# Two-layer hybrid block with S5 scan, causal convolution and gated feed-forward network

A Trainium2 kernel in Tile, and a series of changes to it. Each change is traced through the code, then its result is given.

The kernel streams weight blocks by DMA, splits each into a high and a low F32R part on ScalarE and VectorE, and multiplies them on TensorE against activations split in the same way. While those blocks run, `tick` advances background generators: `s5` scans 32 state pairs through rotation tables kept in DRAM, and `tables` builds those tables. PSUM is shared by tag: "acc" has five one-bank slots, "two" has one slot of two banks and "one" has one slot of one bank. A budget in cost units decides at which tick a generator step is issued, and `u_ready` holds the scan back until its input has been evacuated. Tile orders every reader and writer, and a slot passes on when its earlier tile's accesses are done.

## The inputs

The reference program's inputs, by name, type and shape:

~~~text
x_prompt: float32 [1, 256, 2048]
x_sample: float32 [8, 4, 2048]
state_s5_re: float32 [2, 8, 64, 64]
state_s5_im: float32 [2, 8, 64, 64]
cache_conv: float32 [2, 8, 30, 1024]
cache_ffn_conv: float32 [2, 8, 2, 11264]
p_prompt: float32 [2, 1, 256, 256]
p_sample: float32 [2, 8, 4, 256]
w_in: float32 [2, 2048, 3072]
s5_lam_re: float32 [2, 64, 64]
s5_lam_im: float32 [2, 64, 64]
s5_log_dt: float32 [2, 64]
s5_b_re: float32 [2, 64, 64, 16]
s5_b_im: float32 [2, 64, 64, 16]
s5_c_re: float32 [2, 64, 16, 64]
s5_c_im: float32 [2, 64, 16, 64]
s5_d: float32 [2, 64, 16]
s5_w_glu: float32 [2, 1024, 1024]
conv_w: float32 [2, 31, 1024]
conv_b: float32 [2, 1024]
conv_ln_g: float32 [2, 1024]
conv_ln_b: float32 [2, 1024]
w_out: float32 [2, 2048, 2048]
ln1_g: float32 [2, 2048]
ln1_b: float32 [2, 2048]
ffn_w_up: float32 [2, 2048, 11264]
ffn_conv_w: float32 [2, 3, 11264]
ffn_conv_b: float32 [2, 11264]
ffn_w_down: float32 [2, 5632, 2048]
ln2_g: float32 [2, 2048]
ln2_b: float32 [2, 2048]
pe_w: float32 [2, 256, 2048]
pe_w_gate: float32 [2, 2048, 2048]
ln3_g: float32 [2, 2048]
ln3_b: float32 [2, 2048]
~~~

## The kernel

This version passes the check below. Parts that the changes do not touch are left out, as marked.

~~~python
from contextlib import ExitStack
import concourse.bass as bass
import concourse.tile as tile
from concourse import mybir
from concourse.masks import make_identity
F32 = mybir.dt.float32
F32R = mybir.dt.float32r
I32 = mybir.dt.int32
AF = mybir.ActivationFunctionType
OP = mybir.AluOpType
P = 128
DM = 2048
KD = DM // P
SEQ = 256
NB = 8
NT = 4
TOK = SEQ + NB * NT
DEPTH = 2
GROUPS = 64
ST = 64
CIN = 16
NPAIR = GROUPS // 2
S5C = 8
CVC = 8
CK = 31
FF = 44
FH = (15, 15, 14)
PEK = 2
EPS = 1e-5
ALPHA = (2.0 * DEPTH) ** 0.25
CW = 30 + SEQ + 1
CS = CK - 1 + NT + 1
CBW = CW + NB * CS
STW = CBW - 3
EW = 2 + SEQ + NB * 6
TG = TOK // 3
UB = 8
SB = 8
SPLIT_AHEAD = 2
RAW_BUFS = 4
SUB_BUFS = 5
LO_BUFS = 4
S5_RATE = 1400.0
TICK = 4
LOOK = 1
PRM = {}
_o = 0
# ... lines 48 to 52 left out
NPRM = _o
EPARTS = ((0, 1, 2), (3, 4, 5), (6, 7), (8, 9, 10), (11, 12, 13), (14, 15))
def _order(mat, ms, ks, g):
    ms, ks = list(ms), list(ks)
    out = [(mat, k, m) for k in ks for m in ms[:g]]
    for m in ms[g:]:
        out += [(mat, k, m) for k in ks]
    return out
def layer_phases():
    ph = [("u0", _order("w_in", range(4), range(KD), 4))]
    for j in range(CVC):
        ph.append((f"p{j}", _order("w_in", [8 + j, 16 + j], range(KD), 0)))
        if j == 4:
            ph.append(("u1", _order("w_in", [4, 5], range(KD), 0)))
    ph.append(("u2", _order("w_in", [6], range(KD), 0)))
    ph.append(("u3", _order("w_in", [7], range(KD), 0)))
    ph.append(("oc", _order("w_out", range(KD), range(8, 16), 4)))
    ph.append(("g", _order("s5_w_glu", range(8), range(8), 4)))
    ph.append(("os", _order("w_out", range(KD), range(8), 4)))
    for z, ms in enumerate(EPARTS[:3]):
        ph.append((f"e{z}", _order("pe_w", ms, range(PEK), 0)))
    j0 = 0
    for h, n in enumerate(FH):
        ms = [m for j in range(j0, j0 + n) for m in (j, FF + j)]
        ph.append((f"up{h}", _order("ffn_w_up", ms, range(KD), 4 if h == 0 else 0)))
        ks = list(range(j0, j0 + n))
        dn = [("ffn_w_down", k, m) for m in (0, 1) for k in ks[:-2]]
# ... lines 80 to 87 left out
PHASES = layer_phases()
NBLK = sum(len(b) for _, b in PHASES)
NUNIT = NBLK // UB
assert NUNIT * UB == NBLK
class Core:
    def __init__(self, tc, a, ctx):
        self.tc, self.nc, self.a, self.ctx = tc, tc.nc, a, ctx
        self.bg = []
        self.lz, self.lz_n = None, 0
        self.pos = 0
        self.next_dma = 0
        self.next_hi = 0
        self.next_lo = 0
        self.raw = {}
        self.sub = {}
        self.nblk = DEPTH * NBLK
    def stream_dma(self, upto):
        upto = min(upto, self.nblk // UB - 1)
        while self.next_dma <= upto:
            u = self.next_dma
            t = self.wp.tile([P, UB * P], F32, tag="wraw", name="wraw", bufs=RAW_BUFS)
            self.nc.sync.dma_start(t, self.a["wts"][u])
            self.raw[u] = t
            self.next_dma += 1
    def stream_hi(self, upto):
        upto = min(upto, self.nblk // SB - 1)
        while self.next_hi <= upto:
            s = self.next_hi
            self.stream_dma(s + 1)
            hi = self.wp.tile([P, SB * P], F32R, tag="whi", name="whi", bufs=SUB_BUFS)
            self.nc.scalar.activation(hi, self.raw[s], AF.Copy)
            self.sub[s] = [hi]
            self.next_hi += 1
    def stream_lo(self, upto):
        upto = min(upto, self.nblk // SB - 1)
        while self.next_lo <= upto:
            s = self.next_lo
            self.stream_hi(s)
            lo = self.wp.tile([P, SB * P], F32R, tag="wlo", name="wlo", bufs=LO_BUFS)
            self.nc.vector.tensor_tensor(lo, self.raw.pop(s), self.sub[s][0].bitcast(F32), OP.subtract)
            self.sub[s].append(lo)
            self.next_lo += 1
            self.stream_dma(s + RAW_BUFS)
    def next_block(self):
        s, o = divmod(self.pos, SB)
        if o == 0:
            self.stream_hi(s + SPLIT_AHEAD + 1)
            self.stream_lo(s + SPLIT_AHEAD)
            self.sub.pop(s - 1, None)
        if o % TICK == 0:
            self.tick()
        hi, lo = self.sub[s]
        self.pos += 1
        return hi[:, o * P:(o + 1) * P], lo[:, o * P:(o + 1) * P]
    def start(self, gen, rate):
        b = [gen, rate, 0.0]
        self.bg.append(b)
        return b
    def tick(self):
        for b in list(self.bg):
            b[2] = min(b[2] + b[1], 2 * b[1])
            while b[2] > 0 and self.step(b):
                pass
    def step(self, b):
        try:
            cost = next(b[0])
        except StopIteration:
            if b in self.bg:
                self.bg.remove(b)
            return False
        if cost is None:
            return False
        b[2] -= cost
        return True
    def finish(self, b):
        while b in self.bg:
            self.step(b)
    def pipeline(self, n, stages):
        last = max(d for d, _ in stages)
        for t in range(n + last):
            for d, f in stages:
                if 0 <= t - d < n:
                    f(t - d)
            if t >= last:
                yield
    def lazy(self, gen):
        self.lz, self.lz_n = gen, 0
    def need(self, k):
        while self.lz is not None and self.lz_n <= k + LOOK:
            try:
                next(self.lz)
                self.lz_n += 1
            except StopIteration:
                self.lz = None
    def acc_tile(self):
        return self.ps.tile([P, 512], F32, tag="acc", name="acc", bufs=5)
# ... lines 184 to 202 left out
    def ln_begin(self, n):
        return {"n": n, "i": 0}
    def ln_tile(self, tag, bufs=1):
        return self.lp.tile([P, TOK], F32, tag=tag, name=tag, bufs=bufs)
    def ln_banks(self, st, n):
        if st["n"] != DM:
            return [self.acc_tile() for _ in range(n)]
        t = self.ps.tile([P, 2, 512], F32, tag="two", name="lnp", bufs=1)
        return [t[:, i] for i in range(n)]
# ... lines 212 to 229 left out
    def ln_finish(self, st, fill=None, keep=False):
# ... lines 231 to 233 left out
        V = nc.vector
# ... lines 235 to 242 left out
        q, h, y, t = [self.lp.tile([TG, 3], F32, tag=f"ln_n{k}", name=f"ln_n{k}", bufs=1) for k in range(4)]
        yi = self.lp.tile([TG, 3], I32, tag="ln_ni", name="ln_ni", bufs=1)
# ... lines 245 to 256 left out
        dg = self.lp.tile([TG, 3, TG], F32, tag="ln_dg", name="ln_dg", bufs=1)
# ... lines 258 to 268 left out
    def ln_sub(self, st, v):
        nc = self.nc
        nc.vector.tensor_tensor(v, v, st["md"], OP.subtract)
    def ln_scale(self, st, v):
        t = self.ln_tile("ln_d", 2)
        self.nc.vector.tensor_tensor(t, v, st["r"], OP.mult)
        return t
    def split_hi(self, k, src, scale=1.0):
        self.nc.scalar.activation(self.xh[k], src, AF.Copy, scale=scale)
    def split_lo(self, k, src, scale=1.0):
        if scale == 1.0:
            self.nc.vector.tensor_tensor(self.xl[k], src, self.xh[k].bitcast(F32), OP.subtract)
        else:
            self.nc.vector.scalar_tensor_tensor(self.xl[k], src, scale, self.xh[k].bitcast(F32),
                                                op0=OP.mult, op1=OP.subtract)
    def split_x(self, k, src, scale=1.0):
        self.split_hi(k, src, scale)
        self.split_lo(k, src, scale)
    def xs(self, k):
        self.need(k)
        return self.xh[k], self.xl[k]
    def prm(self, name, i):
        if name in ("ln3_g", "ln3_b"):
            return self.ln3[:, self.layer, int(name == "ln3_b"), i:i + 1]
        o = PRM[name] + i
        return self.par[:, o:o + 1]
    def ln_layer(self, st, which, fill=None):
        nc = self.nc
        self.ln_finish(st, fill)
        gb = [(self.prm(f"ln{which}_g", m), self.prm(f"ln{which}_b", m)) for m in range(KD)]
        def norm(m):
            t = self.ln_scale(st, self.x32[m])
            g, b = gb[m]
            nc.scalar.activation(self.xh[m], t, AF.Identity, bias=b, scale=g)
            nc.scalar.activation(self.x32[m], t, AF.Identity, bias=b, scale=g)
        def low(m):
            nc.vector.tensor_tensor(self.xl[m], self.x32[m], self.xh[m].bitcast(F32), OP.subtract)
        self.lazy(self.pipeline(KD, ((0, lambda m: self.ln_sub(st, self.x32[m])), (1, norm), (3, low))))
    def setup(self, mp):
        nc, a = self.nc, self.a
        C = DEPTH * NPAIR
        V = nc.vector
        slots = []
        def slot():
            n = len(slots)
            t = mp.tile([P, 2 * TOK], F32, tag="sA" if n % 2 else "sB", name="su", bufs=5)
            slots.append(t)
            return t
        cur = [None, 9]
        def tl(w=C):
            k = -(-w // C)
            if cur[1] + k > 9:
                cur[0], cur[1] = slot(), 0
            o = cur[1] * C
            cur[1] += k
            return cur[0][:, o:o + w]
# ... lines 325 to 328 left out
        MG = 12582912.0
        def exp_parts(x, y, n, r, acc, si):
            V.tensor_scalar(y, x, -87.0, 88.0, op0=OP.max, op1=OP.min)
            V.tensor_scalar(n, y, 1.4426950408889634, MG, op0=OP.mult, op1=OP.add)
            V.tensor_scalar(n, n, -MG, None, op0=OP.add)
            V.scalar_tensor_tensor(r, n, -0.693145751953125, y, op0=OP.mult, op1=OP.add)
            V.scalar_tensor_tensor(r, n, -1.4286068203094172e-06, r, op0=OP.mult, op1=OP.add)
            V.tensor_scalar(acc, r, 1.0 / 40320.0, None, op0=OP.mult)
            for f in (5040.0, 720.0, 120.0, 24.0, 6.0, 2.0, 1.0):
                V.scalar_tensor_tensor(acc, acc, 1.0 / f, r, op0=OP.add, op1=OP.mult)
            V.tensor_scalar(si.bitcast(I32), n, 127.0, 8388608.0, op0=OP.add, op1=OP.mult)
            return acc, si
# ... lines 341 to 349 left out
        thr = mp.tile([P, C], F32R, tag="yw", name="thr", bufs=1)
# ... lines 351 to 369 left out
        V.tensor_tensor(em1, em1, s1, OP.add)
        yield 2000.0
        sn, sh, cm, cs = tl(), tl(), tl(), tl()
        nc.scalar.activation(sn, f, AF.Sin, scale=6.283185307179586)
        nc.scalar.activation(sh, f, AF.Sin, scale=3.141592653589793)
        V.scalar_tensor_tensor(cm, sh, -2.0, sh, op0=OP.mult, op1=OP.mult)
        V.tensor_scalar(cs, cm, 1.0, None, op0=OP.add)
        V.tensor_tensor(self.abr, self.mag, cs, OP.mult)
        V.tensor_tensor(self.abi, self.mag, sn, OP.mult)
        nr, den, qr, qi = tl(), tl(), tl(), tl()
        V.tensor_tensor(nr, em1, cs, OP.mult)
        V.tensor_tensor(nr, nr, cm, OP.add)
# ... lines 382 to 390 left out
        V.tensor_tensor(t1, nr, li, OP.mult)
        V.tensor_tensor(qi, qi, t1, OP.subtract)
        V.tensor_tensor(qi, qi, den, OP.mult)
        yield 2500.0
        tp = self.ps.tile([P, 512], F32, tag="one", name="tp", bufs=1)
        qt = mp.tile([C, 2, P], F32, tag="y5", name="qt", bufs=1)
        for i, q in enumerate((qr, qi)):
            nc.tensor.transpose(tp[:C, i * P:(i + 1) * P], q, self.ident)
        V.tensor_copy(qt, tp[:C, :2 * P].rearrange("p (i x) -> p i x", i=2))
        for i in range(2):
            nc.sync.dma_start(self.q_d[i], qt[:, i])
        assert len(slots) <= 5
        W = S5C * ST
        qg = mp.tile([8, 2, DEPTH, S5C, ST], F32, tag="stack", name="qg", bufs=1)
        for i in range(2):
            src = self.q_d[i].rearrange("(x y) z -> x (y z)", y=4)
            nc.sync.dma_start(qg[:, i].rearrange("g l c p -> g (l c) p"), src.rearrange("x (g p) -> g x p", g=8))
        for l in range(DEPTH):
            bt = [slot()[:, :W] for _ in range(2)]
            qbt = self.ps.tile([P, 2, 512], F32, tag="two", name="qb", bufs=1)
            qb = [qbt[:, i] for i in range(2)]
            for i in range(2):
                nc.sync.dma_start(bt[i], a["s5b"][l, i])
                nc.tensor.matmul(qb[i], self.repl, qg[:, i, l].rearrange("g c p -> g (c p)"), start=True, stop=True)
            bb = [slot()[:, :W] for _ in range(2)]
            w1 = slot()[:, :W]
            V.tensor_tensor(bb[0], qb[0], bt[0], OP.mult)
            V.tensor_tensor(w1, qb[1], bt[1], OP.mult)
            V.tensor_tensor(bb[0], bb[0], w1, OP.subtract)
            yield 1800.0
            V.tensor_tensor(bb[1], qb[0], bt[1], OP.mult)
            V.tensor_tensor(w1, qb[1], bt[0], OP.mult)
            V.tensor_tensor(bb[1], bb[1], w1, OP.add)
            yield 1800.0
            for i in range(2):
                for gs in range(2):
                    bm = slot()[:, :W]
                    V.tensor_scalar(bm, bb[i], self.mask2[:, gs:gs + 1], None, op0=OP.mult)
                    o = (2 * i + gs) * ST
                    nc.sync.dma_start(self.bm_d[l, :, :, o:o + ST].rearrange("c p x -> p c x"),
                                      bm.rearrange("p (c s) -> p c s", c=S5C))
            yield 1400.0
    def tables(self, l):
        nc = self.nc
        for i in range(NPAIR):
            col = l * NPAIR + i
            ph = self.tp.tile([P, TOK], I32, tag="ph", name="ph", bufs=1)
            pc = self.tp.tile([P, TOK], I32, tag="pc", name="pc", bufs=1)
            tb = self.tp.tile([P, 2, TOK], F32, tag="tb", name="tb", bufs=1)
            nc.gpsimd.tensor_tensor(ph, self.tix, self.fint[:, col:col + 1].to_broadcast([P, TOK]), OP.mult)
            nc.gpsimd.tensor_tensor(pc, ph, self.quart.to_broadcast([P, TOK]), OP.add)
            sc = 6.283185307179586 / 4294967296.0
            nc.scalar.activation(tb[:, 1], ph, AF.Sin, scale=sc)
            nc.scalar.activation(tb[:, 0], pc, AF.Sin, scale=sc)
            nc.sync.dma_start(self.tab_d[l, i], tb.rearrange("p a t -> p (a t)"))
            self.tabn[l] = i + 1
            yield 1400.0
    def s5(self, l, mp):
        nc, a = self.nc, self.a
        V, G = nc.vector, nc.gpsimd
        if l == 0:
            yield from self.setup(mp)
        tabs = self.tables(l)
        def tab_upto(i):
            while self.tabn[l] <= min(i, NPAIR - 1):
                next(tabs)
        tab_upto(1)
        fin = mp.tile([P, NPAIR, 2, 9], F32, name="fin", tag="fin")
        h0 = mp.tile([P, NPAIR, 2, NB], F32, name="h0", tag="stb", bufs=2)
        ah = fin[:, :, :, 0:NB]
        hw = mp.tile([P, NPAIR, NB], F32, name="hw", tag="y5")
        nc.sync.dma_start(h0, a["h0"][l])
        sl = slice(l * NPAIR, (l + 1) * NPAIR)
        shp = [P, NPAIR, NB]
        ar = self.abr[:, sl].rearrange("p (c o) -> p c o", o=1).to_broadcast(shp)
        ai = self.abi[:, sl].rearrange("p (c o) -> p c o", o=1).to_broadcast(shp)
        G.tensor_tensor(ah[:, :, 0], h0[:, :, 0], ar, OP.mult)
        G.tensor_tensor(hw, h0[:, :, 1], ai, OP.mult)
        G.tensor_tensor(ah[:, :, 0], ah[:, :, 0], hw, OP.subtract)
        G.tensor_tensor(ah[:, :, 1], h0[:, :, 1], ar, OP.mult)
        G.tensor_tensor(hw, h0[:, :, 0], ai, OP.mult)
        G.tensor_tensor(ah[:, :, 1], ah[:, :, 1], hw, OP.add)
        loads, bus = {}, {}
        def load(i):
            if i >= NPAIR:
                return
            c, q = divmod(i, 4)
            tab_upto(i + 3)
            tb = mp.tile([P, 2, TOK], F32, tag="stb", name="stb", bufs=2)
            nc.sync.dma_start(tb.rearrange("p a t -> p (a t)"), self.tab_d[l, i])
            nc.sync.dma_start(self.bpad[q][32 * q:32 * q + 32], self.bm_d[l, c, 32 * q:32 * q + 32])
            loads[i] = tb
        def decay(i):
            d0 = mp.tile([P, 2 * TOK], F32, tag="sd0", name="sd0", bufs=1)
            col = l * NPAIR + i
            nc.scalar.activation(d0.rearrange("p (r t) -> p r t", r=2),
                                 self.mask01.to_broadcast([P, 2, TOK]), AF.Copy, scale=self.mag[:, col:col + 1])
            return d0
        def inject(i):
            c, q = divmod(i, 4)
            bu = self.ps.tile([P, 2, 512], F32, tag="two", name="bu", bufs=1)
            for r in range(2):
                nc.tensor.matmul(bu[:, r, :TOK], self.bpad[q][:, r * P:(r + 1) * P], self.u32[c],
                                 start=True, stop=True)
            return bu
        def out_mat(c):
            ct = mp.tile([P, 3, P], F32, tag="sct", name="sct", bufs=1)
            nc.sync.dma_start(ct[:, 0:2], a["s5c"][l, c])
            return ct
        def out_neg(ct):
            nc.scalar.activation(ct[:, 2], ct[:, 0], AF.Copy, scale=-1.0)
            nc.scalar.activation(ct[:, 1], ct[:, 1], AF.Copy, scale=-1.0)
        def project(c, ct, hs):
            y = self.ps.tile([P, 512], F32, tag="one", name="y", bufs=1)
            for j, (w, s, r) in enumerate(((0, 1, 0), (1, 1, 1), (1, 0, 0), (2, 0, 1))):
                for z in range(4):
                    nc.tensor.matmul(y[32 * z:32 * z + 32, :TOK], ct[:, w, 32 * z:32 * z + 32],
                                     hs[z][s][:, r], start=(j == 0), stop=(j == 3),
                                     tile_position=(0, 32 * z))
            return y
        def gelu(c, y):
            u = self.u32[c]
            y5 = mp.tile([P, TOK], F32, tag="y5", name="y5", bufs=1)
            w = mp.tile([P, TOK], F32, tag="yw", name="yw", bufs=1)
            V.scalar_tensor_tensor(y5, u, self.prm("s5_d", c), y[:, :TOK], op0=OP.mult, op1=OP.add)
            nc.scalar.activation(w, y5, AF.Square)
            V.tensor_scalar(w, w, 0.044715, 1.0, op0=OP.mult, op1=OP.add)
            V.tensor_tensor(w, w, y5, OP.mult)
            nc.scalar.activation(w, w, AF.Tanh, scale=0.7978845608028654)
            V.scalar_tensor_tensor(u, w, 1.0, y5, op0=OP.add, op1=OP.mult)
            self.gdone.append(c)
        def last(t):
            return t[:, SEQ - 1:TOK:NT]
        load(0)
        load(1)
        d0 = decay(0)
        while 0 not in self.u_ready:
            yield None
        bu = inject(0)
        yield 100.0
        hs, prev = [], None
        for i in range(NPAIR):
            c, q = divmod(i, 4)
            tb = loads.pop(i)
            if q == 0:
                ct = out_mat(c) if prev is None else None
            shp = [P, 2, TOK]
            cosb = tb[:, 0:1].to_broadcast(shp)
            sinb = tb[:, 1:2].to_broadcast(shp)
            A = mp.tile(shp, F32, tag="sA", name="sA", bufs=5)
            B = mp.tile(shp, F32, tag="sB", name="sB", bufs=5)
            V.tensor_tensor(A, bu[:, :, :TOK], cosb, OP.mult)
            V.tensor_tensor(B, bu[:, :, :TOK], sinb, OP.mult)
            yield 1340.0
            V.tensor_tensor(A[:, 0], A[:, 0], B[:, 1], OP.add)
            V.tensor_tensor(A[:, 1], A[:, 1], B[:, 0], OP.subtract)
            first = A[:, :, SEQ:TOK].rearrange("p r (b t) -> p r b t", t=NT)[:, :, :, 0]
            V.tensor_tensor(first, first, ah[:, i], OP.add)
            yield 820.0
            if i + 1 < NPAIR:
                while (i + 1) // 4 not in self.u_ready:
                    yield None
                bu = inject(i + 1)
            if prev is not None:
                y = project(*prev)
                ct = out_mat(c)
            Af = A.rearrange("p r t -> p (r t)")
            V.tensor_tensor_scan(Af, d0, Af, 0.0, OP.mult, OP.add)
            if i + 1 < NPAIR:
                d0 = decay(i + 1)
            yield 680.0
            V.tensor_tensor(B, A, cosb, OP.mult)
            V.tensor_tensor(A, A, sinb, OP.mult)
            load(i + 2)
            G.tensor_tensor(fin[:, i, 0], last(B[:, 0]), last(A[:, 1]), OP.subtract)
            G.tensor_tensor(fin[:, i, 1], last(A[:, 0]), last(B[:, 1]), OP.add)
            hs.append((A, B))
            yield 1340.0
            if prev is not None:
                gelu(prev[0], y)
                prev = None
                yield 1400.0
            if q == 3:
                out_neg(ct)
                prev, hs = (c, ct, hs), []
        gelu(prev[0], project(*prev))
        nc.sync.dma_start(a["fin"][l], fin)
    def mixer(self, l, ph):
        nc, a = self.nc, self.a
        V = nc.vector
        with self.tc.tile_pool(name="mx", bufs=1) as mp:
            self.u32 = [mp.tile([P, TOK], F32, name=f"u32_{c}", tag=f"u32_{c}") for c in range(S5C)]
            cvo = [mp.tile([P, TOK], F32, name=f"cvo_{c}", tag=f"cvo_{c}") for c in range(CVC)]
            self.u_ready, self.gdone = set(), []
            scan = self.start(self.s5(l, mp), S5_RATE)
            def ev_u(m, acc):
                nc.scalar.activation(self.u32[m], acc, AF.Copy)
                self.u_ready.add(m)
            self.run(ph["u0"], self.xs, ev_u)
            cst = self.ln_begin(CVC * P)
            stacks, cbuf = {}, {}
            def stack(j):
                cb = cbuf.pop(j)
                d = self.dp.tile([P, CBW], F32, tag="cb_d", name="cb_d", bufs=2)
                nc.sync.dma_start(d, cb)
                out = mp.tile([P, 4, STW], F32, tag="stack", name="stack", bufs=1)
                for s in range(4):
                    nc.sync.dma_start(out[32 * s:32 * s + 32], d[:, s:s + STW].rearrange("(b c) w -> c b w", b=4))
                nc.sync.dma_start(a["convo"][l, j], cb)
                cw = mp.tile([P, 4, 8, 32], F32, tag="cw", name="cw", bufs=1)
                nc.sync.dma_start(cw, a["convw"][l, j])
                stacks[j] = (out, cw)
            def window(t, b, off):
                w = t[:, b, off:off + (NB - 1) * CS + NT]
                return bass.AP(tensor=w.tensor, offset=w.offset, ap=[list(w.ap[0]), [CS, NB], [1, NT]])
            def conv(j):
                st, cw = stacks.pop(j)
                o = self.acc_tile()
                for k in range(8):
                    if k % 2:
                        self.tick()
                    for b in range(4):
                        nc.tensor.matmul(o[32 * b:32 * b + 32, :SEQ], cw[:, b, k], st[:, b, 4 * k:4 * k + SEQ],
                                         start=(k == 0), stop=False, tile_position=(0, 32 * b))
                    for b in range(4):
                        nc.tensor.matmul(o[32 * b:32 * b + 32, SEQ:TOK], cw[:, b, k], window(st, b, CW + 4 * k),
                                         start=False, stop=(k == 7), tile_position=(0, 32 * b))
                nc.scalar.activation(cvo[j], o[:, :TOK], AF.Identity, bias=self.prm("conv_b", j))
                self.ln_acc(cst, cvo[j])
            for j in range(CVC):
                cb = mp.tile([P, CBW], F32, tag="cbuf", name="cbuf", bufs=1)
                nc.sync.dma_start(cb, a["convi"][l, j])
                cbuf[j] = cb
                part = {}
                def ev(m, acc):
                    t = mp.tile([P, TOK], F32, tag="cvt", name="cvt", bufs=3)
# ... lines 627 to 631 left out
                    v = part["v"]
                    V.scalar_tensor_tensor(cb[:, 30:30 + SEQ], t[:, :SEQ], 1.0, v[:, :SEQ],
                                           op0=OP.add, op1=OP.mult)
                    new = cb[:, CW:].rearrange("p (b t) -> p b t", t=CS)[:, :, CK - 1:CK - 1 + NT]
                    V.scalar_tensor_tensor(new, t[:, SEQ:].rearrange("p (b t) -> p b t", t=NT), 1.0,
                                           v[:, SEQ:].rearrange("p (b t) -> p b t", t=NT),
                                           op0=OP.add, op1=OP.mult)
                self.run(ph[f"p{j}"], self.xs, ev)
                if j:
                    conv(j - 1)
                stack(j)
                if j == 4:
                    self.run(ph["u1"], self.xs, ev_u)
            self.run(ph["u2"], self.xs, ev_u)
            conv(CVC - 1)
            self.run(ph["u3"], self.xs, ev_u)
            self.ln_finish(cst, keep=True)
            th = {}
            def c_norm(j):
                t = self.ln_scale(cst, cvo[j])
                nc.scalar.activation(cvo[j], t, AF.Identity, bias=self.prm("conv_ln_b", j),
                                     scale=self.prm("conv_ln_g", j))
                nc.scalar.activation(t, cvo[j], AF.Tanh, scale=0.5)
                th[j] = t
            def c_silu(j):
                V.scalar_tensor_tensor(cvo[j], th.pop(j), 1.0, cvo[j], op0=OP.add, op1=OP.mult)
                self.split_hi(j, cvo[j], 0.5)
            self.lazy(self.pipeline(CVC, ((0, lambda j: self.ln_sub(cst, cvo[j])), (1, c_norm), (2, c_silu),
                                          (3, lambda j: self.split_lo(j, cvo[j], 0.5)))))
            def ev_oc(m, acc):
                V.scalar_tensor_tensor(self.x32[m], self.x32[m], ALPHA, acc, op0=OP.mult, op1=OP.add)
                if m >= 4:
                    while self.gdone:
                        c = self.gdone.pop(0)
                        self.split_x(8 + c, self.u32[c])
# ... lines 667 to 671 left out
            def ev_g(m, acc):
                t = mp.tile([P, TOK], F32, tag="cvt", name="gt", bufs=3)
                nc.scalar.activation(t, acc, AF.Tanh, scale=0.25)
                V.scalar_tensor_tensor(t, t, 1.0, self.u32[m], op0=OP.add, op1=OP.mult)
                self.split_x(m, t, 0.25)
# ... lines 677 to 679 left out
            def ev_os(m, acc):
                V.tensor_tensor(self.x32[m], self.x32[m], acc, OP.add)
                self.ln_acc(st, self.x32[m])
            self.run(ph["os"], self.xs, ev_os)
        return st
    def load_p(self, l):
        nc = self.nc
        p32 = self.tp.tile([P, PEK, TOK], F32, name="p32", tag="tb", bufs=1)
        nc.sync.dma_start(p32, self.a["pt"][l])
        nc.scalar.activation(self.phi, p32, AF.Copy)
        nc.vector.tensor_tensor(self.plo, p32, self.phi.bitcast(F32), OP.subtract)
    def embed_part(self, ph, z, e):
        self.run(ph[f"e{z}"], lambda k: (self.phi[:, k], self.plo[:, k]),
                 lambda m, acc: self.nc.scalar.activation(e[m % 8], acc, AF.Copy, scale=0.5))
    def ffn(self, l, ph, st, e8):
        nc, a = self.nc, self.a
        V = nc.vector
        with self.tc.tile_pool(name="ff", bufs=1) as fp:
            NH = 2 * max(FH)
            ring = [fp.tile([P, EW], F32, name=f"fe{i}", tag=f"fe{i}") for i in range(3)]
            for t in ring:
                nc.gpsimd.memset(t[:, 0:2], 0.0)
            nh = max(FH)
            hh = [fp.tile([P, TOK], F32R, name=f"hh{i}", tag=f"hh{i}") for i in range(nh)]
            hl = [fp.tile([P, TOK], F32R, name=f"hl{i}", tag=f"hl{i}") for i in range(nh)]
            tabs = self.start(self.tables(l + 1), 150.0) if l + 1 < DEPTH else None
            cnt = [0]
            half = {}
            def samp(t, o, n):
                return t[:, o:o + NB * 6].rearrange("p (b x) -> p b x", x=6)[:, :, :n]
            def ev_up(m, acc):
                e = ring[cnt[0] % 3]
                cnt[0] += 1
                j = m % FF
                z = 2 * (j - j0) + m // FF
                es = e[:, 2 + SEQ:].rearrange("p (b x) -> p b x", x=6)
                nc.gpsimd.tensor_copy(es[:, :, 0:2], cache[:, z])
                nc.scalar.activation(e[:, 2:2 + SEQ], acc[:, :SEQ], AF.Copy)
                nc.scalar.activation(es[:, :, 2:6], acc[:, SEQ:].rearrange("p (b t) -> p b t", t=NT), AF.Copy)
                o = fp.tile([P, EW], F32, tag="fo", name="fo", bufs=3)
                w = EW - 2
# ... lines 721 to 724 left out
                V.scalar_tensor_tensor(o[:, :w], e[:, 0:EW - 2], self.prm("ffn_conv_w0", m), o[:, :w],
                                       op0=OP.mult, op1=OP.add)
                nc.gpsimd.tensor_copy(stage[:, z, :, 0], e[:, SEQ:EW:6])
                nc.gpsimd.tensor_copy(stage[:, z, :, 1], e[:, SEQ + 1:EW:6])
                if m < FF:
                    half[j] = o
                    return
                g = half.pop(j)
                th = fp.tile([P, EW], F32, tag="fth", name="fth", bufs=3)
                nc.scalar.activation(th[:, :w], g[:, :w], AF.Tanh, scale=0.5)
                V.scalar_tensor_tensor(g[:, :w], th[:, :w], 1.0, g[:, :w], op0=OP.add, op1=OP.mult)
                h = th[:, :TOK]
                V.tensor_tensor(h[:, :SEQ], g[:, :SEQ], o[:, :SEQ], OP.mult)
                V.tensor_tensor(h[:, SEQ:].rearrange("p (b t) -> p b t", t=NT),
                                self.samp4(g), self.samp4(o), OP.mult)
# ... lines 740 to 744 left out
            def ev_d0(m, acc):
                V.scalar_tensor_tensor(self.x32[m], self.x32[m], ALPHA, acc, op0=OP.mult, op1=OP.add)
            def ev_dn(m, acc):
                V.tensor_tensor(self.x32[m], self.x32[m], acc, OP.add)
                if last:
                    self.ln_acc(st, self.x32[m])
            j0 = 0
            for h, n in enumerate(FH):
                last = h == len(FH) - 1
                cache = fp.tile([P, NH, NB, 2], F32, name="fcache", tag="fcache")
                nc.sync.dma_start(cache[:, :2 * n], a["ffni"][l][:, j0:j0 + n].rearrange("p j g b t -> p (j g) b t"))
                stage = fp.tile([P, NH, 9, 2], F32, name="fstage", tag="fstage")
# ... lines 757 to 763 left out
    def samp4(self, t):
        w = t[:, SEQ + 2:SEQ + 2 + (NB - 1) * 6 + NT]
        return bass.AP(tensor=w.tensor, offset=w.offset, ap=[list(w.ap[0]), [6, NB], [1, NT]])
    def embed(self, l, ph, st, e8):
        nc, a = self.nc, self.a
        V = nc.vector
        with self.tc.tile_pool(name="pg", bufs=1) as ep:
            e = e8 + [ep.tile([P, TOK], F32, name=f"e{m}", tag=f"e{m}") for m in range(8, KD)]
            self.ln_layer(st, 2, lambda z: self.embed_part(ph, 3 + z, e[8:]))
            st3 = self.ln_begin(DM)
            def ev(m, acc):
                t = ep.tile([P, TOK], F32, tag="et", name="et", bufs=2)
                nc.scalar.activation(t, acc, AF.Tanh, scale=0.5)
                V.scalar_tensor_tensor(t, t, 1.0, e[m], op0=OP.add, op1=OP.mult)
                V.scalar_tensor_tensor(self.x32[m], self.x32[m], ALPHA, t, op0=OP.mult, op1=OP.add)
                self.ln_acc(st3, self.x32[m])
# ... lines 780 to 784 left out
        def out(m):
            t = self.ln_scale(st3, self.x32[m])
            nc.scalar.activation(self.x32[m], t, AF.Identity, bias=self.prm("ln3_b", m), scale=self.prm("ln3_g", m))
            nc.sync.dma_start(a["y"][m], self.x32[m])
        for _ in self.pipeline(KD, ((0, lambda m: self.ln_sub(st3, self.x32[m])), (1, out))):
            pass
    def build(self):
        nc, tc, a = self.nc, self.tc, self.a
        ctx = self.ctx
        self.pp = ctx.enter_context(tc.tile_pool(name="pp", bufs=1))
        self.wp = ctx.enter_context(tc.tile_pool(name="wp", bufs=1))
        self.lp = ctx.enter_context(tc.tile_pool(name="lp", bufs=1))
        self.tp = ctx.enter_context(tc.tile_pool(name="tp", bufs=1))
        self.ps = ctx.enter_context(tc.tile_pool(name="ps", bufs=1, space=bass.MemoryType.PSUM))
        self.dp = ctx.enter_context(tc.tile_pool(name="dp", bufs=1, space=bass.MemoryType.DRAM))
        pp = self.pp
        self.x32 = [pp.tile([P, TOK], F32, name=f"x32_{k}") for k in range(KD)]
        self.xh = [pp.tile([P, TOK], F32R, name=f"xh_{k}") for k in range(KD)]
        self.xl = [pp.tile([P, TOK], F32R, name=f"xl_{k}") for k in range(KD)]
        self.ones_v = pp.tile([P, P], F32, name="ones_v")
        self.ones_d = pp.tile([P, P], F32, name="ones_d")
        self.ones_1 = pp.tile([P, P], F32, name="ones_1")
        self.ident = pp.tile([P, P], F32, name="ident")
        self.quart = pp.tile([P, 1], I32, name="quart")
        self.tix = pp.tile([P, TOK], I32, name="tix")
        self.mask01 = pp.tile([P, 1, TOK], F32, name="mask01")
        self.bpad = [pp.tile([P, 256], F32, name=f"bpad{q}") for q in range(4)]
        for k in range(0, 4):
            nc.sync.dma_start(self.x32[k], a["xt"][k])
        self.stream_dma(0)
        for k in range(4, KD):
            nc.sync.dma_start(self.x32[k], a["xt"][k])
        nc.vector.memset(self.ones_v, 1.0 / (CVC * P))
        nc.vector.memset(self.ones_d, 1.0 / DM)
        nc.vector.memset(self.ones_1, 1.0)
        make_identity(nc, self.ident)
        nc.gpsimd.memset(self.quart, 1 << 30)
        nc.gpsimd.iota(self.tix[:, :SEQ], pattern=[[1, SEQ]], base=0, channel_multiplier=0)
        nc.gpsimd.iota(self.tix[:, SEQ:], pattern=[[0, NB], [1, NT]], base=0, channel_multiplier=0)
        nc.gpsimd.memset(self.mask01, 1.0)
        nc.gpsimd.memset(self.mask01[:, 0, 0:1], 0.0)
        nc.gpsimd.memset(self.mask01[:, 0, SEQ:TOK:NT], 0.0)
        for q in range(4):
            nc.gpsimd.memset(self.bpad[q], 0.0)
        self.lazy(self.pipeline(KD, ((0, lambda k: self.split_hi(k, self.x32[k])),
                                     (1, lambda k: self.split_lo(k, self.x32[k])))))
        self.ln3 = pp.tile([P, DEPTH, 2, KD], F32, name="ln3")
        nc.sync.dma_start(self.ln3, a["ln3"])
        self.mask2 = pp.tile([P, 2], F32, name="mask2")
        self.repl = pp.tile([8, P], F32, name="repl")
        nc.sync.dma_start(self.mask2, a["mask2"])
        nc.sync.dma_start(self.repl, a["repl"])
        self.tabn = [0] * DEPTH
        C = DEPTH * NPAIR
        self.mag = pp.tile([P, C], F32, name="mag")
        self.abr = pp.tile([P, C], F32, name="abr")
        self.abi = pp.tile([P, C], F32, name="abi")
        self.fint = pp.tile([P, C], I32, name="fint")
        self.phi = pp.tile([P, PEK, TOK], F32R, name="phi")
        self.plo = pp.tile([P, PEK, TOK], F32R, name="plo")
        self.bm_d = self.dp.tile([DEPTH, S5C, P, 256], F32, name="bm_d")
        self.tab_d = self.dp.tile([DEPTH, NPAIR, P, 2 * TOK], F32, name="tab_d")
        self.q_d = self.dp.tile([2, C, P], F32, name="q_d")
        ph = dict(PHASES)
        for l in range(DEPTH):
            self.layer = l
            self.par = pp.tile([P, NPRM], F32, name="par", tag="par", bufs=1)
            nc.sync.dma_start(self.par, a["prm"][l])
            st = self.mixer(l, ph)
            with tc.tile_pool(name="e8", bufs=1) as ep:
                e8 = [ep.tile([P, TOK], F32, name=f"e{m}", tag=f"e{m}") for m in range(8)]
# ... lines 856 to 858 left out
def hybrid_kernel(tc, a):
    with tc.manual_schedule(), ExitStack() as ctx:
        Core(tc, a, ctx).build()
def _pack(inp):
# ... lines 863 to 876 left out
    def feat(xp, xs):
        x = np.concatenate([xp.reshape(SEQ, -1), xs.reshape(NB * NT, -1)], 0)
        return np.ascontiguousarray(x.T)
    o["xt"] = feat(f["x_prompt"], f["x_sample"]).reshape(KD, P, TOK)
    o["pt"] = np.stack([feat(f["p_prompt"][l], f["p_sample"][l]).reshape(PEK, P, TOK).transpose(1, 0, 2)
                        for l in range(DEPTH)])
    prm = np.zeros((DEPTH, P, NPRM), np.float32)
    for l in range(DEPTH):
        def put(name, v):
            v = v.reshape(-1, P).T
            prm[l, :, PRM[name]:PRM[name] + v.shape[1]] = v
# ... lines 888 to 892 left out
    o["prm"] = prm
    o["ln3"] = np.stack([f[n].reshape(DEPTH, KD, P) for n in ("ln3_g", "ln3_b")], 1).transpose(3, 0, 1, 2)
    def st(v):
        return v.reshape(DEPTH, NPAIR, 2, ST).transpose(2, 3, 0, 1).reshape(P, DEPTH * NPAIR)
    ld = np.broadcast_to(f["s5_log_dt"][..., None], (DEPTH, GROUPS, ST))
    o["s5par"] = np.stack([st(f["s5_lam_re"]), st(f["s5_lam_im"]), st(ld)], 1)
    o["s5b"] = np.stack([f[n].reshape(DEPTH, S5C, 8, ST, CIN).transpose(0, 2, 4, 1, 3).reshape(DEPTH, P, S5C * ST)
                         for n in ("s5_b_re", "s5_b_im")], 1)
    c = np.zeros((DEPTH, S5C, 2, ST, 2, 4, 2, CIN), np.float32)
    for i, n in enumerate(("s5_c_re", "s5_c_im")):
        v = f[n].reshape(DEPTH, S5C, 4, 2, CIN, ST)
        for gs in range(2):
            c[:, :, gs, :, i, :, gs, :] = v[:, :, :, gs].transpose(0, 1, 4, 2, 3)
    o["s5c"] = c.reshape(DEPTH, S5C, P, 2, P)
    o["h0"] = np.stack([f[n].reshape(DEPTH, NB, NPAIR, 2, ST).transpose(0, 3, 4, 2, 1).reshape(DEPTH, P, NPAIR, NB)
                        for n in ("state_s5_re", "state_s5_im")], 3)
    cw = np.zeros((DEPTH, CVC, 4, 32, 4, 8, 32), np.float32)
    w = np.zeros((DEPTH, 32, CVC * P), np.float32)
    w[:, :CK] = f["conv_w"]
    w = w.reshape(DEPTH, 8, 4, CVC, 4, 32).transpose(0, 3, 2, 5, 4, 1)
    for i in range(32):
        cw[:, :, :, i, :, :, i] = w[:, :, :, i]
    o["convw"] = cw.reshape(DEPTH, CVC, P, 4, 8, 32)
    cv = np.zeros((DEPTH, CVC, P, CBW), np.float32)
    cc = f["cache_conv"].reshape(DEPTH, NB, CK - 1, CVC, P).transpose(0, 3, 4, 1, 2)
    for b in range(NB):
        cv[..., CW + b * CS:CW + b * CS + CK - 1] = cc[:, :, :, b]
    o["convi"] = cv
    o["ffni"] = f["cache_ffn_conv"].reshape(DEPTH, NB, 2, 2, FF, P).transpose(0, 5, 4, 3, 1, 2)
    m2 = np.zeros((P, 2), np.float32)
    for g in range(8):
        m2[g * CIN:(g + 1) * CIN, g % 2] = 1.0
    o["mask2"] = m2
    rp = np.zeros((8, P), np.float32)
    for g in range(8):
        rp[g, g * CIN:(g + 1) * CIN] = 1.0
    o["repl"] = rp
    return {k: np.ascontiguousarray(v) for k, v in o.items()}
OUTS = {
# ... lines 932 to 950 left out
def kernel(**inputs):
# ... lines 952 to 956 left out
    for name, v in packed.items():
        arrays[f"in_{name}_dram"] = v
        a[name] = nc.dram_tensor(f"in_{name}_dram", v.shape, F32, kind="ExternalInput").ap()
    for i, (name, shape) in enumerate(OUTS.items()):
        a[name] = nc.dram_tensor(f"out_{i}_dram", shape, F32, kind="ExternalOutput").ap()
# ... lines 962 to 966 left out
~~~

## The check

Each version is built for the chip and then run in the instruction-level simulator with its race detector on. The run must end, and the outputs must be finite and agree with the reference within bounds. A version can fail by a data race (a PSUM bank conflict among them), a semaphore race, a deadlock, NaN or inf, wrong values, a read of memory that it has not written, or a refusal by the build. The simulator fills memory that was never written with NaN and refuses most reads of bytes that still belong to an earlier tile. Tile gives a tile its slot at its first write; tiles of one tag take their slots in the order in which the code first writes them, while other ready work may be reordered; a deadlock over slots is found when the kernel is built.

## Change 1, to the kernel above

This one passes the check and is taken as given; some later changes start from it.

~~~diff
--- before.py
+++ after.py
@@ -40,8 +40,7 @@
 RAW_BUFS = 4
 SUB_BUFS = 5
 LO_BUFS = 4
-S5_RATE = 1400.0
-TICK = 4
+S5_RATE = 2800.0
 LOOK = 1
 PRM = {}
 _o = 0
@@ -134,7 +133,6 @@
             self.stream_hi(s + SPLIT_AHEAD + 1)
             self.stream_lo(s + SPLIT_AHEAD)
             self.sub.pop(s - 1, None)
-        if o % TICK == 0:
             self.tick()
         hi, lo = self.sub[s]
         self.pos += 1
@@ -541,16 +539,15 @@
             B = mp.tile(shp, F32, tag="sB", name="sB", bufs=5)
             V.tensor_tensor(A, bu[:, :, :TOK], cosb, OP.mult)
             V.tensor_tensor(B, bu[:, :, :TOK], sinb, OP.mult)
-            yield 1340.0
             V.tensor_tensor(A[:, 0], A[:, 0], B[:, 1], OP.add)
             V.tensor_tensor(A[:, 1], A[:, 1], B[:, 0], OP.subtract)
             first = A[:, :, SEQ:TOK].rearrange("p r (b t) -> p r b t", t=NT)[:, :, :, 0]
             V.tensor_tensor(first, first, ah[:, i], OP.add)
-            yield 820.0
             if i + 1 < NPAIR:
                 while (i + 1) // 4 not in self.u_ready:
                     yield None
                 bu = inject(i + 1)
+            yield 2200.0
             if prev is not None:
                 y = project(*prev)
                 ct = out_mat(c)
@@ -558,14 +555,13 @@
             V.tensor_tensor_scan(Af, d0, Af, 0.0, OP.mult, OP.add)
             if i + 1 < NPAIR:
                 d0 = decay(i + 1)
-            yield 680.0
             V.tensor_tensor(B, A, cosb, OP.mult)
             V.tensor_tensor(A, A, sinb, OP.mult)
             load(i + 2)
             G.tensor_tensor(fin[:, i, 0], last(B[:, 0]), last(A[:, 1]), OP.subtract)
             G.tensor_tensor(fin[:, i, 1], last(A[:, 0]), last(B[:, 1]), OP.add)
             hs.append((A, B))
-            yield 1340.0
+            yield 2050.0
             if prev is not None:
                 gelu(prev[0], y)
                 prev = None
@@ -605,10 +601,8 @@
                 return bass.AP(tensor=w.tensor, offset=w.offset, ap=[list(w.ap[0]), [CS, NB], [1, NT]])
             def conv(j):
                 st, cw = stacks.pop(j)
-                o = self.acc_tile()
+                o = self.ps.tile([P, 512], F32, tag="one", name="cvps", bufs=1)
                 for k in range(8):
-                    if k % 2:
-                        self.tick()
                     for b in range(4):
                         nc.tensor.matmul(o[32 * b:32 * b + 32, :SEQ], cw[:, b, k], st[:, b, 4 * k:4 * k + SEQ],
                                          start=(k == 0), stop=False, tile_position=(0, 32 * b))
@@ -702,7 +696,7 @@
             nh = max(FH)
             hh = [fp.tile([P, TOK], F32R, name=f"hh{i}", tag=f"hh{i}") for i in range(nh)]
             hl = [fp.tile([P, TOK], F32R, name=f"hl{i}", tag=f"hl{i}") for i in range(nh)]
-            tabs = self.start(self.tables(l + 1), 150.0) if l + 1 < DEPTH else None
+            tabs = self.start(self.tables(l + 1), 300.0) if l + 1 < DEPTH else None
             cnt = [0]
             half = {}
             def samp(t, o, n):
~~~

## Change 2, on top of change 1

~~~diff
--- before.py
+++ after.py
@@ -543,6 +543,7 @@
             V.tensor_tensor(A[:, 1], A[:, 1], B[:, 0], OP.subtract)
             first = A[:, :, SEQ:TOK].rearrange("p r (b t) -> p r b t", t=NT)[:, :, :, 0]
             V.tensor_tensor(first, first, ah[:, i], OP.add)
+            yield 820.0
             if i + 1 < NPAIR:
                 while (i + 1) // 4 not in self.u_ready:
                     yield None
@@ -601,8 +602,10 @@
                 return bass.AP(tensor=w.tensor, offset=w.offset, ap=[list(w.ap[0]), [CS, NB], [1, NT]])
             def conv(j):
                 st, cw = stacks.pop(j)
-                o = self.ps.tile([P, 512], F32, tag="one", name="cvps", bufs=1)
+                o = self.acc_tile()
                 for k in range(8):
+                    if k % 2:
+                        self.tick()
                     for b in range(4):
                         nc.tensor.matmul(o[32 * b:32 * b + 32, :SEQ], cw[:, b, k], st[:, b, 4 * k:4 * k + SEQ],
                                          start=(k == 0), stop=False, tile_position=(0, 32 * b))
@@ -696,7 +699,7 @@
             nh = max(FH)
             hh = [fp.tile([P, TOK], F32R, name=f"hh{i}", tag=f"hh{i}") for i in range(nh)]
             hl = [fp.tile([P, TOK], F32R, name=f"hl{i}", tag=f"hl{i}") for i in range(nh)]
-            tabs = self.start(self.tables(l + 1), 300.0) if l + 1 < DEPTH else None
+            tabs = self.start(self.tables(l + 1), 150.0) if l + 1 < DEPTH else None
             cnt = [0]
             half = {}
             def samp(t, o, n):
~~~

The change returns conv's accumulator to acc_tile with ticks between its taps, adds a yield before inject(i + 1), and sets the rate of tables back to 150. Two things are to be checked: whether the steps that tick runs inside conv need no slot that waits on conv's unfinished o, and whether all of tab_d for the next layer is written before s5 loads it.

`o` comes from `acc_tile`, tag "acc" with `bufs=5`. The generators that `self.tick()` steps allocate PSUM only as "two" (`bu`, `qb`) and "one" (`y`, `tp`); `tables` allocates none. Inside `conv`, `inject(i + 1)` waits for the two multiplies that read the old `bu`, issued before the new `yield 820.0`. `project` waits for the gelu of the preceding chunk, issued four pairs earlier, and `out_mat(c)` for the matmuls of the `project` above it. All of these are issued earlier and none follows the evacuation of `o`, so TensorE reaches the remaining taps.

At rate 150, one tick per 8 blocks, the 1408 up blocks of `ffn` give 176 ticks, which pay for 19 of 32 tables. `load(i)`, however, first calls `tab_upto(i + 3)`, which runs `next(tabs)` until `self.tabn[l]` exceeds `min(i, NPAIR - 1)` for that argument. Every `tables` generator starts at 0 and sets `self.tabn[l] = i + 1` after the store, so that count means all lower entries are stored. Tile makes the load of `self.tab_d[l, i]` wait for its store.

Verdict: it passes the check.

Result: the version passed the check.

## Change 3, to the kernel above

~~~diff
--- before.py
+++ after.py
@@ -546,7 +546,6 @@
             V.tensor_tensor(A[:, 1], A[:, 1], B[:, 0], OP.subtract)
             first = A[:, :, SEQ:TOK].rearrange("p r (b t) -> p r b t", t=NT)[:, :, :, 0]
             V.tensor_tensor(first, first, ah[:, i], OP.add)
-            yield 820.0
             if i + 1 < NPAIR:
                 while (i + 1) // 4 not in self.u_ready:
                     yield None
~~~

The change removes the yield of 820 between the addition into first and inject(i + 1), so both are issued in one step. Two things are to be checked: whether the bu slot that inject(i + 1) takes is released by reads already issued, and whether the sA and sB rings keep all four pairs in hs until project has read them.

`bu` has tag "two" with `bufs=1`. Its only readers are the multiplies into `A` and `B`, both issued before `yield 1340.0`, which stays. The joined step issues the additions into `A` and `first`, and then `inject(i + 1)`. Its first matmul waits for those two VectorE reads, which wait for the earlier matmuls, the earlier load of `tb` and the readers of the tiles that last held the slots of `A` and `B`, all issued earlier. Nothing issued after `inject` is needed to free the slot. The test of `u_ready` still ends a step with `yield None`, so the main loop can go on to evacuate the missing block.

"sA" and "sB" have five slots each. `hs` keeps four pairs of a chunk and the first pair of the next chunk takes the fifth. In that pair `project(*prev)` issues its 16 matmuls before `yield 680.0`. The next pair writes its `A` and `B` after the later `yield 1340.0` and the gelu, so the slots it takes have all their readers issued. A yield charges its cost and marks where the budget may pause: the order of statements inside `s5` is the same without it.

Verdict: it passes the check.

Result: the version passed the check.

## Change 4, on top of change 1

~~~diff
--- before.py
+++ after.py
@@ -397,37 +397,43 @@
         V.tensor_copy(qt, tp[:C, :2 * P].rearrange("p (i x) -> p i x", i=2))
         for i in range(2):
             nc.sync.dma_start(self.q_d[i], qt[:, i])
+        mask2 = tl(2)
+        nc.sync.dma_start(mask2, a["mask2"])
         assert len(slots) <= 5
-        W = S5C * ST
-        qg = mp.tile([8, 2, DEPTH, S5C, ST], F32, tag="stack", name="qg", bufs=1)
-        for i in range(2):
-            src = self.q_d[i].rearrange("(x y) z -> x (y z)", y=4)
-            nc.sync.dma_start(qg[:, i].rearrange("g l c p -> g (l c) p"), src.rearrange("x (g p) -> g x p", g=8))
+        HC = S5C // 2
+        W = HC * ST
         for l in range(DEPTH):
-            bt = [slot()[:, :W] for _ in range(2)]
-            qbt = self.ps.tile([P, 2, 512], F32, tag="two", name="qb", bufs=1)
-            qb = [qbt[:, i] for i in range(2)]
-            for i in range(2):
-                nc.sync.dma_start(bt[i], a["s5b"][l, i])
-                nc.tensor.matmul(qb[i], self.repl, qg[:, i, l].rearrange("g c p -> g (c p)"), start=True, stop=True)
-            bb = [slot()[:, :W] for _ in range(2)]
-            w1 = slot()[:, :W]
-            V.tensor_tensor(bb[0], qb[0], bt[0], OP.mult)
-            V.tensor_tensor(w1, qb[1], bt[1], OP.mult)
-            V.tensor_tensor(bb[0], bb[0], w1, OP.subtract)
-            yield 1800.0
-            V.tensor_tensor(bb[1], qb[0], bt[1], OP.mult)
-            V.tensor_tensor(w1, qb[1], bt[0], OP.mult)
-            V.tensor_tensor(bb[1], bb[1], w1, OP.add)
-            yield 1800.0
-            for i in range(2):
+            for z in range(2):
+                bt, qb, bb, w1 = slot(), slot(), slot(), slot()
+                bt = bt[:, :2 * W].rearrange("p (i x) -> p i x", i=2)
+                qb = qb[:, :2 * W].rearrange("p (i c s) -> p i c s", i=2, c=HC)
+                bb = bb[:, :2 * W].rearrange("p (i x) -> p i x", i=2)
+                w1 = w1[:, :W]
+                nc.sync.dma_start(bt, a["s5b"][l][:, :, z * W:(z + 1) * W])
+                for i in range(2):
+                    src = self.q_d[i].rearrange("(l c x) y -> l c (x y)", l=DEPTH, c=S5C)[l]
+                    src = src.rearrange("c (g p) -> g c p", g=8)[:, z * HC:(z + 1) * HC]
+                    for g in range(8):
+                        nc.sync.dma_start(qb[CIN * g:CIN * g + CIN, i],
+                                          src[g:g + 1].to_broadcast([CIN, HC, ST]))
+                qf = qb.rearrange("p i c s -> p i (c s)")
+                V.tensor_tensor(bb[:, 0], qf[:, 0], bt[:, 0], OP.mult)
+                V.tensor_tensor(w1, qf[:, 1], bt[:, 1], OP.mult)
+                V.tensor_tensor(bb[:, 0], bb[:, 0], w1, OP.subtract)
+                V.tensor_tensor(bb[:, 1], qf[:, 0], bt[:, 1], OP.mult)
+                V.tensor_tensor(w1, qf[:, 1], bt[:, 0], OP.mult)
+                V.tensor_tensor(bb[:, 1], bb[:, 1], w1, OP.add)
+                yield 2000.0
                 for gs in range(2):
-                    bm = slot()[:, :W]
-                    V.tensor_scalar(bm, bb[i], self.mask2[:, gs:gs + 1], None, op0=OP.mult)
-                    o = (2 * i + gs) * ST
-                    nc.sync.dma_start(self.bm_d[l, :, :, o:o + ST].rearrange("c p x -> p c x"),
-                                      bm.rearrange("p (c s) -> p c s", c=S5C))
-            yield 1400.0
+                    bm = slot()[:, :2 * W].rearrange("p (c i s) -> p c i s", c=HC, i=2)
+                    for i in range(2):
+                        V.tensor_scalar(bm[:, :, i], bb[:, i].rearrange("p (c s) -> p c s", c=HC),
+                                        mask2[:, gs:gs + 1], None, op0=OP.mult)
+                    for i in range(2):
+                        o = (2 * i + gs) * ST
+                        nc.sync.dma_start(self.bm_d[l, z * HC:(z + 1) * HC, :, o:o + ST].rearrange("c p x -> p c x"),
+                                          bm[:, :, i])
+                yield 800.0
     def tables(self, l):
         nc = self.nc
         for i in range(NPAIR):
~~~

The change rebuilds the second half of setup in half-width pieces, replacing the repl matmul with broadcast DMAs from q_d and loading mask2 into a tl column. Two things are to be checked: whether the slot holding mask2 stays unclaimed by later slot() tiles until its last read, and whether the slice of a["s5b"][l] has the same dimension order as its destination bt.

`mask2 = tl(2)` takes one column of a `su` tile, one of at most five made so far. Each round over `l` and `z` makes six `slot()` tiles, three per tag, and issues all their reads within the round. Tile releases a slot only after every access of its tile, so the slot of `mask2` stays held until the last `V.tensor_scalar`. Four slots of that tag serve three new tiles a round, so this place holds.

`_pack` stacks two arrays of shape (DEPTH, P, 512) on axis 1, so `a["s5b"][l]` is [2, 128, 512]. The slice for `z` is [2, 128, 256], real or imaginary part first. `bt` is viewed by `"p (i x) -> p i x"` as [128, 2, 256], partition first. Both sides are 256 rows of 256 elements, paired in order: source row 128·i + p lands in partition (128·i + p) // 2, half p % 2.

Partitions 0 to 63 thus hold two real rows each and 64 to 127 two imaginary rows. `bb`, `bm_d`, `bpad` and `inject` carry the mixture on, and the states in `fin` come out wrong.

Verdict: it gives wrong values.

Result: the version gave wrong values.

~~~text
output 0 (1, 256, 2048): relative error 1.024e-02 (under 2e-2 is asked for); farthest at (0, 235, 1183): -0.06154976785182953 for -0.11380966752767563
output 1 (8, 4, 2048): relative error 7.510e-03 (under 2e-2 is asked for); farthest at (3, 3, 1101): 1.4819600582122803 for 1.4499918222427368
output 2 (2, 1, 64, 64): relative error 1.399e+00 (under 2e-2 is asked for); farthest at (1, 0, 59, 0): 0.07981761544942856 for -0.09728914499282837
output 3 (2, 1, 64, 64): relative error 1.395e+00 (under 2e-2 is asked for); farthest at (1, 0, 8, 2): -0.12455800175666809 for 0.061664093285799026
output 4 (2, 1, 30, 1024): relative error 5.302e-03 (under 2e-2 is asked for); farthest at (1, 0, 20, 622): -0.12495461851358414 for -0.1466161012649536
[cut]
~~~
